# A change to a kernel

A Trainium2 kernel in Tile. Each change is traced through the code before it is run; then its result is given, and at the end why.

## The inputs

From the reference program:

~~~python
D_MODEL = 1024
BATCH = 1
SEQ = 256
DEPTH = 1
CTX_LEN = 256
GRID_W = 64
D_CONV = 1024
CONV_W = 3
N_Q_HEADS = 8
N_KV_HEADS = 2
HEAD_DIM = 128
GROUP = N_Q_HEADS // N_KV_HEADS
ROPE_THETA = 10000.0
D_FF = 2816
Q_BLOCK = 128
EPS = 1e-6
N_MOD = 9
Q_W = N_Q_HEADS * HEAD_DIM
KV_W = N_KV_HEADS * HEAD_DIM
PIECE_WIDTHS = (D_CONV, D_CONV, D_CONV, Q_W, KV_W, KV_W, 2 * D_MODEL)
D_IN = int(sum(PIECE_WIDTHS))
SPLITS = tuple(int(s) for s in np.cumsum(PIECE_WIDTHS)[:-1])
DEPTH_2 = 2
CHUNK = 64
A_HEADS = 4
A_WIDTH = D_MODEL
A_HEAD_DIM = A_WIDTH // A_HEADS
CONV_WIDTH = 4
B_HEADS = 8
B_WIDTH = D_MODEL
B_HEAD_DIM = B_WIDTH // B_HEADS
SB_BLOCK = 128
POOL_WINDOWS = (2, 4, 8, 16)
C_GROUPS = len(POOL_WINDOWS)
C_WIDTH = 2 * D_MODEL
C_GROUP_DIM = C_WIDTH // C_GROUPS
N_EVEN = (DEPTH_2 + 1) // 2
N_ODD = DEPTH_2 // 2
EVEN_SPLITS = [A_WIDTH] * 5 + [A_HEADS] * 2 + [B_WIDTH] * 4
EVEN_IN = sum(EVEN_SPLITS)
EVEN_OUT = A_WIDTH + B_WIDTH
ODD_IN = 2 * C_WIDTH
def setup_inputs(seed=0):
    out = dict(first_inputs(seed))
    for name, value in second_inputs(seed + 1).items():
        if name != "x":
            out[name + "_2"] = value
    return out
def setup_inputs(seed=0):
    import zlib
    import numpy as np
    out = dict(_drawn_inputs(seed))
    spreads = {}
    factors = {'q_norm_g': 8.0,
     'k_norm_g': 8.0,
     'post_norm_g_2': 2.909,
     'bias_i_2': 64.0,
     'head_norm_g_2': 4.2}
    for name, (base, spread) in spreads.items():
        noise = np.random.default_rng([zlib.crc32(name.encode()), seed]).standard_normal(out[name].shape)
        drawn = base * np.exp(spread * noise) if base else spread * noise
        out[name] = __import__('jax').numpy.asarray(drawn.astype(out[name].dtype))
    for name, factor in factors.items():
        out[name] = (out[name] * factor).astype(out[name].dtype)
    return out
~~~

## The kernel

This version passes the check below. Parts that the changes do not touch are left out, as marked.

~~~python
from contextlib import ExitStack
import concourse.bass as bass
import concourse.tile as tile
from concourse import mybir
from concourse._compat import with_exitstack
from concourse.masks import make_identity
F32 = mybir.dt.float32
F32R = mybir.dt.float32r
AF = mybir.ActivationFunctionType
ALU = mybir.AluOpType
AX = mybir.AxisListType
P = 128
D = 1024
KC = D // P
T = 256
DFF = 2816
EPS = 1e-6
SPLIT = 512
@with_exitstack
def block_kernel(ctx: ExitStack, tc: tile.TileContext, a: dict, out: bass.AP):
    nc = tc.nc
    PE, ACT, DVE, POOL = nc.tensor, nc.scalar, nc.vector, nc.gpsimd
    cst = ctx.enter_context(tc.tile_pool(name="cst", bufs=1))
    wp = ctx.enter_context(tc.tile_pool(name="wp", bufs=3))
    bp = ctx.enter_context(tc.tile_pool(name="bp", bufs=42))
    tp = ctx.enter_context(tc.tile_pool(name="tp", bufs=12))
    sp = ctx.enter_context(tc.tile_pool(name="sp", bufs=4))
    pmm = ctx.enter_context(tc.tile_pool(name="pmm", bufs=4, space=bass.MemoryType.PSUM))
    pax = ctx.enter_context(tc.tile_pool(name="pax", bufs=4, space=bass.MemoryType.PSUM))
    def issue_behind(i, earlier):
        for e in earlier:
            tc.add_manual_dep(i.ins, e.ins.name,
                              mybir.DependencyInfo(mybir.DependencyClass.NoSync, mybir.DependencyReason.DATA),
                              reason="issue order")
        return i
    def mmt(name):
        return pmm.tile([P, 512], F32, tag="mm", name=name)
    def axt(name):
        return pax.tile([P, 512], F32, tag="ax", name=name)
    def tmp(name, tag=None):
        return tp.tile([P, 512], F32, tag="t", name=name)
    def big(name, dt=F32):
        return bp.tile([P, 512], dt, tag="B", name=name)
    def pair(t):
        return t.rearrange("p (j n) -> p j n", j=2)
    ident = cst.tile([P, P], F32, tag="ident", name="ident")
# ... lines 47 to 51 left out
    mhalf = cst.tile([P, 4], F32, tag="mhalf", name="mhalf")
# ... lines 53 to 56 left out
    POOL.affine_select(mask_le, ones, pattern=[[1, P]], compare_op=ALU.is_ge, fill=0.0, base=0, channel_multiplier=-1)
    POOL.affine_select(mask_lt, ones, pattern=[[1, P]], compare_op=ALU.is_gt, fill=0.0, base=0, channel_multiplier=-1)
    POOL.affine_select(gt_m, ones, pattern=[[-1, P]], compare_op=ALU.is_gt, fill=0.0, base=0, channel_multiplier=1)
# ... lines 60 to 62 left out
    def load_vec_rows(name, parts, eng=POOL):
        rows = sum(n for _, n in parts)
        raw = tmp("vraw_" + name)[:, 0:P]
        o = 0
        offs = []
        for src, n in parts:
# ... lines 69 to 73 left out
        ps = axt("pv_" + name)
# ... lines 75 to 80 left out
    raw0, n0, _ = load_vec_rows("s", [(v8(a["c"]), 8), (a["c_ctx"].rearrange("(k p) -> k p", p=P), 8)], ACT)
    raw1, n1, _ = load_vec_rows("a", [
        (v8(a["b_mod"]), 72), (v8(a["norm1_g"]), 8), (v8(a["norm2_g"]), 8), (v8(a["norm3_g"]), 8),
        (a["final_g"].rearrange("(k p) -> k p", p=P), 8)])
    sc = cst.tile([P, KC, 2], F32, tag="sc", name="sc")
    ps0 = axt("pv_s")
    PE.transpose(ps0[:, :n0], raw0[:n0, :], ident[:n0, :n0])
    ACT.activation(sc.rearrange("p k s -> p s k"), ps0[:, 0:16].rearrange("p (s k) -> p s k", s=2), AF.Silu)
    def wload(src, kn, ncol, name):
        raw = wp.tile([P, 2112], F32, tag="wr", name="wr_" + name)
        rv = raw[:, :kn * ncol].rearrange("p (k n) -> p k n", k=kn)
        i = nc.sync.dma_start(rv, src.rearrange("(k p) n -> p k n", p=P))
# ... lines 93 to 99 stand in the diff
        for k0 in range(0, kn, hk):
            m = min(hk, kn - k0)
            wh = wp.tile([P, 1024], F32R, tag="wh", name=f"wh{k0}_{name}", bufs=5)
            wl = wp.tile([P, 1024], F32R, tag="wl", name=f"wl{k0}_{name}", bufs=5)
            hv, lv = (t[:, :m * ncol].rearrange("p (k n) -> p k n", k=m) for t in (wh, wl))
# ... lines 105 to 119 stand in the diff
        PE.matmul(ps, lhsT=wh, rhs=xl, start=False, stop=False)
        PE.matmul(ps, lhsT=wl, rhs=xh, start=False, stop=stop)
    def fm_block(ps, w, kn, c, xs, first=True, last=True):
        for k in range(kn):
            mm3(ps, (w[k][0][:, c * P:(c + 1) * P], w[k][1][:, c * P:(c + 1) * P]), xs[k],
                first and k == 0, last and k == kn - 1)
    def fm_two(ps, w, kn, xs, c=0, first=True, last=True):
        for k in range(kn):
# ... lines 128 to 131 left out
    def tm_two(ps, w, kn, xs, first=True, last=True):
        for k in range(kn):
            xh, xl = xs[k]
            for t in range(2):
                s = slice(t * P, (t + 1) * P)
                mm3(ps[:, t * T:(t + 1) * T], (xh[:, s], xl[:, s]), w[k], first and k == 0 and t == 0,
                    last and k == kn - 1 and t == 1)
    def wcol(src, c0, n=256):
        return src[0, :, c0:c0 + n]
    mods = cst.tile([P, 2, 9, KC], F32, tag="mods", name="mods")
# ... lines 142 to 149 left out
    late, late_pool = [], []
    def mod01_load(u):
        q, c = u
        src = a["w_mod"][0].rearrange("(k p) n -> p k n", p=P)
        res = []
# ... lines 155 to 161 left out
        ps = axt(f"pm01_{q}{c}")
# ... lines 163 to 169 left out
    def mod01_col(u, row):
        q, c = u
        pt = axt(f"pmT_{q}{c}")
# ... lines 173 to 176 left out
    def mod01_acc(u, rv):
        q, c = u
        acc = big(f"macc01_{q}{c}")
# ... lines 180 to 188 left out
    def mod_sum(acc, nm, dst, bias, s=1):
        pt = axt(f"pmS{nm}")
# ... lines 191 to 194 left out
        src = red.rearrange("p (s c) -> p s c", s=s) if s > 1 else red
        DVE.tensor_tensor(dst, src, bias, ALU.add)
    def to_fm(src, nm):
        res = []
# ... lines 199 to 215 left out
    for s in range(2):
        for t in range(2):
            for hf in range(2):
                sq = tmp(f"sqi{s}{t}{hf}")
# ... lines 220 to 233 left out
    DVE.tensor_tensor(dg1.rearrange("p (t n) -> p t n", t=4), ident[:, None, :].broadcast_to([P, 4, P]),
                      r1c[:, :, None].broadcast_to([P, 4, P]), ALU.mult)
    prb1 = axt("prb1")
    PE.matmul(prb1, lhsT=ones, rhs=dg1, start=True, stop=True)
    r1b = big("r1b")
    ACT.copy(r1b, prb1)
    wa = wsplit(W1I[0, 0:512, 0:256], 4, 256, "f1a0", POOL)
    wb = wsplit(W1I[0, 0:512, DFF:DFF + 256], 4, 256, "f1b0", POOL)
    for u in U0[2:4]:
# ... lines 243 to 258 stand in the diff
                        mod_sum(acc[:, hf * 512:(hf + 1) * 512], f"{chunk}{s}{hf}", mods[:, s, chunk, c4],
                                bmod[:, chunk * KC + 4 * hf:chunk * KC + 4 * hf + 4])
            yield
    def sq_mean(res, nm, scale=None):
        acc = tmp(f"sqa_{nm}", "sqa")
        for q in range(4):
            dst = acc if q == 0 else tmp(f"sq_{nm}{q}", "sq")
            if scale is None:
                ACT.activation(dst, res[q], AF.Square)
            else:
                for j in range(2):
                    ACT.activation(dst[:, j * T:(j + 1) * T], res[q][:, j * T:(j + 1) * T], AF.Square,
                                   scale=scale[:, 2 * q + j:2 * q + j + 1])
# ... lines 272 to 275 left out
        ps = axt(f"psq_{nm}")
# ... lines 277 to 282 left out
        v = sp.tile([P, 2], F32, tag="rv", name=f"rv_{nm}")
# ... lines 284 to 291 left out
        ps = axt(f"prb_{nm}")
# ... lines 293 to 297 left out
        ps = rbc(rc, nm)
# ... lines 299 to 301 left out
    def gained(res, g, nm):
        xs = []
        for q in range(4):
# ... lines 305 to 308 left out
            xs += split_pair(h, nm, q)
        return xs
    def bc2(r):
        return r[:, None, :].broadcast_to([P, 2, T])
    def scale_plus_one(g, s, chunk, nm):
        G = sp.tile([P, KC], F32, tag="G", name=f"G_{nm}", bufs=4)
        DVE.scalar_tensor_tensor(G, mods[:, s, chunk, :], 1.0, g, ALU.add, ALU.mult)
        return G
# ... lines 317 to 324 stand in the diff
        xs = []
        for k in range(KC):
# ... lines 327 to 339 stand in the diff
        N = n * T
        parts = [(0, 6), (6, 6), (12, 6), (18, 4)]
        for f0, fn in parts:
            hs = []
            for g in range(fn // 2):
                c0 = (f0 + 2 * g) * P
                if first and f0 == 0 and g == 0:
# ... lines 347 to 350 left out
                if n == 2:
                    for j in range(2):
                        pa, pb = mmt(f"pa{nm}{c0}{j}"), mmt(f"pb{nm}{c0}{j}")
                        fm_block(pa, wa, KC, j, xs)
                        fm_block(pb, wb, KC, j, xs)
                        hs += [swi(pa, pb, f"{nm}{f0}{g}{j}")]
                else:
                    pa, pb = mmt(f"pa{nm}{c0}"), mmt(f"pb{nm}{c0}")
                    fm_two(pa, wa, KC, xs)
                    fm_two(pb, wb, KC, xs)
# ... lines 361 to 368 stand in the diff
            if n == 2 and f0 + fn == 22:
                ws = [wsplit(w_out[0, f0 * P:(f0 + fn) * P, g * 256:(g + 1) * 256], fn, 256, f"{nm}o{f0}_{g}")
                      for g in range(4)]
                for i, (res, s) in enumerate(streams):
                    for g in range(4):
                        ps = mmt(f"po{nm}{f0}{g}{s}")
                        fm_two(ps, ws[g], fn, [(H[:, i * T:(i + 1) * T], L[:, i * T:(i + 1) * T]) for H, L in hs])
# ... lines 376 to 382 left out
            for g in range(4):
                w = wsplit(w_out[0, f0 * P:(f0 + fn) * P, g * 256:(g + 1) * 256], fn, 256, f"{nm}o{f0}_{g}")
                if n == 2:
                    for j in range(2):
# ... lines 387 to 389 left out
                        for i, (res, s) in enumerate(streams):
                            d = res[g][:, j * T:(j + 1) * T]
                            DVE.scalar_tensor_tensor(d, ps[:, i * T:(i + 1) * T], gates[i][:, k:k + 1], d,
                                                     ALU.mult, ALU.add)
                else:
                    ps = mmt(f"po{nm}{f0}{g}")
                    fm_two(ps, w, fn, hs)
                    res = streams[0][0]
                    for j in range(2):
# ... lines 399 to 405 stand in the diff
        ACT.activation(s, pa, AF.Silu)
        h = tmp(f"sh_{nm}", "sh")
        DVE.tensor_tensor(h, s, pb, ALU.mult)
        H = big(f"hh_{nm}", F32R)
        L = big(f"hl_{nm}", F32R)
        split(H, L, h)
        return H, L
    def gate(s, chunk, f, nm):
        G = sp.tile([P, KC], F32, tag="gate", name=f"gate_{nm}", bufs=3)
# ... lines 415 to 417 left out
    xs = []
    pab = [mmt(f"pab{i}") for i in range(4)]
    for q in range(4):
        if q == 0:
            wa += wsplit(W1I[0, 512:1024, 0:256], 4, 256, "f1a0b", POOL)
            wb += wsplit(W1I[0, 512:1024, DFF:DFF + 256], 4, 256, "f1b0b", POOL)
        for u in U0[2 * q + 4:2 * q + 6]:
            mraw[u] = mod01_load(u)
        for k in range(2 * q, 2 * q + 2):
            G = sp.tile([P, 2], F32, tag="G1", name=f"G1{k}")
            DVE.tensor_scalar(G, mods[:, :, 1, k], 1.0, g1[:, k:k + 1], ALU.add, ALU.mult)
# ... lines 429 to 436 stand in the diff
                mod01_acc(u, mraw[u])
            else:
                mod01_col(u, mod01_mm(u, mraw[u]))
        for k in range(2 * q, 2 * q + 2):
            for i, (w, j) in enumerate(((wa, 0), (wb, 0), (wa, 1), (wb, 1))):
                mm3(pab[i], (w[k][0][:, j * P:(j + 1) * P], w[k][1][:, j * P:(j + 1) * P]), xs[k], k == 0, k == KC - 1)
    first = [swi(pab[0], pab[1], "f1f0"), swi(pab[2], pab[3], "f1f1")]
    raw2, n2, _ = load_vec_rows("b", [
# ... lines 445 to 455 left out
    raw3, n3, _ = load_vec_rows("c", [(v8(a["pool_scale_2"]), 16)])
# ... lines 457 to 470 left out
    for _ in sd:
        pass
    W1 = a["w_in"]
# ... lines 474 to 477 left out
    for nm in ("q", "k"):
# ... lines 479 to 482 left out
        POOL.tensor_tensor(ct, cs_[:, 0], gb[:, None, :].broadcast_to([P, 2, P]), ALU.mult)
# ... lines 484 to 486 left out
        for j in range(2):
            for b in range(2):
                POOL.tensor_tensor(o5[:, j, :, b, :], s5[:, j, :, b, :], g4[:, :, 1 - b, :], ALU.mult)
        rope[nm] = (ct, st, gb)
# ... lines 491 to 499 stand in the diff
        POOL.tensor_tensor(r, s2, mhalf[:, 0:4], ALU.pow)
        n = tmp(f"hn_{nm}", "nt")
        DVE.tensor_tensor(n.rearrange("p (h d) -> p h d", h=4), ps.rearrange("p (h d) -> p h d", h=4),
                          r[:, :, None].broadcast_to([P, 4, P]), ALU.mult)
        ct, st, gb = rope[which]
        for i, t in enumerate(rtok):
            sl = slice(i * nh * P, (i + 1) * nh * P)
            src = n[:, sl].rearrange("p (h d) -> p h d", h=nh)
            d = dst[:, sl].rearrange("p (h d) -> p h d", h=nh)
            if t is None:
                DVE.tensor_tensor(d, src, gb[:, None, :].broadcast_to([P, nh, P]), ALU.mult)
                continue
            u = tmp(f"hu_{nm}{i}", "nh")
            u4 = u[:, :nh * P].rearrange("p (h a b c) -> p h a b c", a=2, b=2, c=32)
            s4 = n[:, sl].rearrange("p (h a b c) -> p h a b c", a=2, b=2, c=32)
            stv = st[:, t].rearrange("p (a b c) -> p a b c", a=2, b=2)
            for b in range(2):
                for aa in range(2):
                    DVE.tensor_tensor(u4[:, :, aa, b, :], s4[:, :, aa, 1 - b, :],
                                      stv[:, aa, b, :][:, None, :].broadcast_to([P, nh, 32]), ALU.mult)
# ... lines 520 to 572 stand in the diff
            p = tmp(f"p{h}{t}", "sh")
# ... lines 574 to 586 stand in the diff
            osp[h], osp[h + 1] = [(oH[:, j * T:(j + 1) * T], oL[:, j * T:(j + 1) * T]) for j in range(2)]
        split(osp[h][0], osp[h][1], po[:, :T])
    def fm_pair(w_src, c0, xs, nm, kn=KC):
        w = wsplit(wcol(w_src, c0), kn, 256, nm)
# ... lines 591 to 604 stand in the diff
        for j in range(2):
            k = 2 * g + j
            uj, yj = u[:, j * T:(j + 1) * T], y[:, j * T:(j + 1) * T]
# ... lines 608 to 627 stand in the diff
        sg2 = tmp(f"sga{g}", "cg")
        ACT.activation(sg2, pg2, AF.Sigmoid)
        pm2 = fm_pair(a["w_branch_attn"], c0, osp, f"ba{g}")
        m2 = tmp(f"m2{g}", "y")
        DVE.tensor_tensor(m2, pm2, sg2, ALU.mult)
        DVE.tensor_tensor(m, m, m2, ALU.add)
        H = big(f"mh{g}", F32R)
        L = big(f"ml{g}", F32R)
# ... lines 636 to 638 left out
        ps = fm_pair(a["w_out"], g * 256, msp, f"wo{g}")
# ... lines 640 to 644 left out
    xs = mod_split(xl_, 0, g3, 6, 7, "n3")
    ffn(streams, xs, a["ffn2_w_in"], a["ffn2_w_out"], [gate(0, 8, 0.5, "f2")], "f2")
    fpg = sp.tile([P, KC], F32, tag="G", name="fpg")
    DVE.tensor_tensor(fpg, gfin, preg[:, 0, :], ALU.mult)
    xs = gained(xl_, fpg, "e")
# ... lines 650 to 652 left out
    t = sp.tile([P, 2], F32, tag="rt", name="m2s")
    DVE.tensor_tensor(t, rc1, rc1, ALU.mult)
    DVE.tensor_tensor(t, t, m2, ALU.mult)
    rt = rcol(t, "fin2")
# ... lines 657 to 664 left out
    def tm_pair(c0, nm, func=AF.Copy):
        w = wsplit(wcol(WE, c0), KC, 256, nm)
        ps = mmt("p" + nm)
# ... lines 668 to 674 stand in the diff
    nw = 264
    raw = wp.tile([P, KC * nw], F32, tag="wr", name="wr_vb0")
    rv = raw.rearrange("p (k n) -> p k n", k=KC)
    nc.sync.dma_start(rv[:, :, 0:256], wcol(WE, 7176).rearrange("(k p) n -> p k n", p=P))
    nc.sync.dma_start(rv[:, :, 256:264], wcol(WE, 5120, 8).rearrange("(k p) n -> p k n", p=P))
    w = []
    for k0 in (0, 4):
        wh = wp.tile([P, 4 * nw], F32R, tag="wh", name=f"wh_vb0{k0}", bufs=5)
        wl = wp.tile([P, 4 * nw], F32R, tag="wl", name=f"wl_vb0{k0}", bufs=5)
# ... lines 684 to 689 stand in the diff
        for t in range(2):
# ... lines 691 to 697 stand in the diff
            d = xl_[q][:, j * T:(j + 1) * T]
            if q == 0 and j == 0:
                r1 = rbc(rc1, "fin")
            DVE.scalar_tensor_tensor(d, d, gfin[:, 2 * q + j:2 * q + j + 1], r1, ALU.mult, ALU.mult)
    def stick_head(h, q_, k_, ob):
        g, j = h // 2, h % 2
        pz = axt(f"pz{h}")
        PE.matmul(pz[:, 0:T], lhsT=k_[:, 0:P], rhs=q_, start=True, stop=True)
        PE.matmul(pz[:, T:T + P], lhsT=k_[:, P:T], rhs=q_[:, P:T], start=True, stop=True)
# ... lines 707 to 733 stand in the diff
        if g:
            vb.append(tm_pair(7176 + g * 256, f"vb{g}"))
        ps = fm_pair(WE, 5128 + g * 256, xs, f"qb{g}")
        q_ = big(f"qbs{g}")
        DVE.scalar_tensor_tensor(pair(q_), pair(ps), SC, bc2(rtb), ALU.mult, ALU.mult)
        ps = fm_pair(WE, 6152 + g * 256, xs, f"kb{g}")
        k_ = big(f"kbs{g}")
        rmul(k_, ps)
        ob = big(f"osb{g}")
# ... lines 743 to 749 stand in the diff
        u = tmp(f"cu{g}")
        rmul(u, ps)
        acc = big(f"qk{g}")
        for j in range(2):
            k = 2 * g + j
            s, d = u[:, j * T:(j + 1) * T], acc[:, j * T:(j + 1) * T]
            ACT.activation(d, s, AF.Copy, scale=cqk[:, 3, k:k + 1])
            for tap in (2, 1, 0):
                sh = 3 - tap
# ... lines 759 to 768 stand in the diff
            PE.transpose(pgt[0:4, i * T + t * P:i * T + (t + 1) * P], gts[:, t, 4 * i:4 * i + 4], ident)
    gif = big("gif")
    gi, gf = gif[0:4, 0:T], gif[0:4, T:2 * T]
    DVE.tensor_scalar(gi, pgt[0:4, 0:T], bif[:, 0:1], None, ALU.add)
    DVE.tensor_scalar(gf, pgt[0:4, T:2 * T], bif[:, 1:2], None, ALU.add)
# ... lines 774 to 781 stand in the diff
    DVE.tensor_tensor_scan(Mrow, aa, zero4, 0.0, ALU.max, ALU.add)
    DVE.tensor_tensor(mt, bb, Mrow, ALU.add)
    ACT.activation(em, mt, AF.Exp, scale=-1.0)
    ps = axt("pgc")
    for i, src in enumerate((aa, em)):
        for t in range(2):
            PE.transpose(ps[:, (2 * i + t) * 4:(2 * i + t + 1) * 4], src[:, t * P:(t + 1) * P], ident[0:4, 0:4])
    gcol = sp.tile([P, 2, 2, 4], F32, tag="gc", name="gc", bufs=1)
    DVE.tensor_copy(gcol, ps[:, 0:16].rearrange("p (i t h) -> p i t h", i=2, t=2))
    wts = []
    for h in range(4):
        pm = axt(f"pM{h}")
        PE.matmul(pm[:, :T], lhsT=sel[:, h, :], rhs=Mrow, start=True, stop=True)
# ... lines 795 to 807 stand in the diff
        split(H, L, y)
        dst.extend((H[:, j * T:(j + 1) * T], L[:, j * T:(j + 1) * T]) for j in range(2))
    def zgate(c0, nm):
# ... lines 811 to 817 stand in the diff
        pss = axt(f"pS{h}")
        kq = [(qk[4 + h][:, d * T:(d + 1) * T], qk[h][:, d * T:(d + 1) * T]) for d in range(2)]
        for d in range(2):
            PE.matmul(pss[:, 0:T], lhsT=kq[d][0][:, 0:P], rhs=kq[d][1], start=(d == 0), stop=(d == 1))
        for d in range(2):
            PE.matmul(pss[:, T:T + P], lhsT=kq[d][0][:, P:T], rhs=kq[d][1][:, P:T], start=(d == 0), stop=(d == 1))
        DVE.scalar_tensor_tensor(wts[h][:, 0:384], pss[:, 0:384], 1.0 / 16, wts[h][:, 0:384], ALU.mult, ALU.mult)
    oas = []
    def mlstm_head(h):
        st = wts[h]
        hh = tmp(f"hh{h}")
        sm = sp.tile([P, 8], F32, tag="sm", name=f"sm{h}", bufs=3)
        for t in range(2):
            pn = axt(f"pn{h}{t}")
            for s in range(t + 1):
                lt = st[:, t * P:(t + 1) * P] if s == 0 else st[:, T:T + P]
                PE.matmul(pn[:, 0:256], lhsT=lt, rhs=va[h][:, s * 256:(s + 1) * 256], start=(s == 0), stop=(s == t))
            for s in range(t + 1):
                lt = st[:, t * P:(t + 1) * P] if s == 0 else st[:, T:T + P]
                PE.matmul(pn[:, 256:384], lhsT=lt, rhs=ones, start=(s == 0), stop=(s == t))
            DVE.tensor_scalar(sm[:, t:t + 1], pn[:, 256:257], -1.0, gcol[:, 1, t, h:h + 1], ALU.mult, ALU.max)
            DVE.tensor_scalar(sm[:, t:t + 1], pn[:, 256:257], sm[:, t:t + 1], None, ALU.max)
            DVE.reciprocal(sm[:, 2 + t:3 + t], sm[:, t:t + 1])
            DVE.scalar_tensor_tensor(hh[:, t * 256:(t + 1) * 256], pn[:, 0:256], sm[:, 2 + t:3 + t],
                                     oas[h][:, t * 256:(t + 1) * 256], ALU.mult, ALU.mult)
            sq = tmp(f"hsq{h}{t}")
# ... lines 844 to 849 stand in the diff
            DVE.tensor_scalar(v, v, sm[:, 6 + t:7 + t], None, ALU.mult)
            for d in range(2):
                PE.transpose(pt[:, d * T + t * P:d * T + (t + 1) * P], v[:, d * P:(d + 1) * P], ident)
        return pt
    def mlstm_out(h, pt, z):
        y = tmp(f"ya{h}")
        for d in range(2):
            DVE.scalar_tensor_tensor(y[:, d * T:(d + 1) * T], pt[:, d * T:(d + 1) * T], hng[:, 2 * h + d:2 * h + d + 1],
                                     z[:, d * T:(d + 1) * T], ALU.mult, ALU.mult)
        silu_mul_split(yas, y, f"a{h}")
# ... lines 860 to 867 stand in the diff
        DVE.tensor_tensor(y, osb[g], z, ALU.mult)
        silu_mul_split(ybs, y, f"b{g}")
    WO = a["w_out_ab_2"]
    pso = [mmt(f"pwo{g}") for g in range(4)]
    for half, ys in ((0, yas), (1, ybs)):
        for g in range(4):
            w = wsplit(WO[0, half * 1024:(half + 1) * 1024, g * 256:(g + 1) * 256], KC, 256, f"wo{half}{g}")
            fm_two(pso[g], w, KC, ys, 0, half == 0, half == 1)
    gp = sp.tile([P, KC], F32, tag="G", name="gp")
    DVE.tensor_tensor(gp, preg[:, 1, :], postg[:, 0, :], ALU.mult)
    As, Bs, ys = [], [], []
    for q in range(4):
        A = big(f"oA{q}")
# ... lines 881 to 884 left out
    acc = tmp("sqa_po")
    for q in range(4):
# ... lines 887 to 891 left out
        for j in range(2):
            sl = slice(j * T, (j + 1) * T)
# ... lines 894 to 898 left out
    xs = []
# ... lines 900 to 912 left out
    for g in range(8):
        win = g // 2
        ps = fm_pair(WC, g * 256, xs, f"pp{g}")
# ... lines 916 to 918 left out
        pv = pair(p)
        for lv in range(win + 1):
            sh = 1 << lv
# ... lines 922 to 932 left out
        H = big(f"plh{g}", F32R)
        L = big(f"pll{g}", F32R)
# ... lines 935 to 937 left out
        ps = fm_pair(WC, 2048 + g * 256, xs, f"zz{g}")
# ... lines 939 to 942 left out
    ym = []
    for g in range(4):
        w = wsplit(a["pool_w_2"][0, g], 4, 512, f"pw{g}")
        for i in range(2):
# ... lines 947 to 953 left out
            H = big(f"ymh{g}{i}", F32R)
            L = big(f"yml{g}{i}", F32R)
            split(H, L, y)
            ym += [(H[:, j * T:(j + 1) * T], L[:, j * T:(j + 1) * T]) for j in range(2)]
    x3 = [[big(f"x3{t}{hf}") for hf in range(2)] for t in range(2)]
    for t in range(2):
        for hf in range(2):
            ps = axt(f"px3{t}{hf}")
            for k in range(4):
                kk = 4 * hf + k
                PE.transpose(ps[:, k * P:(k + 1) * P],
                             xl_[kk // 2][:, (kk % 2) * T + t * P:(kk % 2) * T + (t + 1) * P], ident)
            ACT.copy(x3[t][hf], ps)
    pgb = [big(f"pgb{hf}") for hf in range(2)]
# ... lines 968 to 994 stand in the diff
        'head_norm_g_2', 'w_out_ab_2', 'w_in_c_2', 'pool_w_2', 'pool_scale_2', 'w_out_c_2']
_OUTS = [((1, 256, 1024), 'float32')]
def _tables():
# ... lines 998 to 1021 left out
    data = {n: _np.ascontiguousarray(inputs[n]) for n in _INS}
# ... lines 1023 to 1032 left out
~~~

## The check

Each version is built for the chip and then run in the instruction-level simulator with its race detector on. The run must end, and the outputs must be finite and agree with the reference within bounds. A version can fail by a data race, a semaphore race, a deadlock, NaN or inf, wrong values, a read of memory that it has not written, or a refusal by the build. The simulator fills memory that was never written with NaN and refuses most reads of bytes that still belong to an earlier tile. Tile gives a tile its slot at its first write; tiles of one tag take their slots in the order in which the code first writes them, while other ready work may be reordered; a deadlock over slots is found when the kernel is built.

## Change 1, to the kernel above

~~~diff
--- before.py
+++ after.py
@@ -93,7 +93,7 @@
         if len(late) == 4 * KC:
             issue_behind(i, late[-1:])
         return raw, rv
-    def wsplit(src, kn, ncol, name, eng=DVE):
+    def wsplit(src, kn, ncol, name, eng=DVE, behind=None):
         _, rv = wload(src, kn, ncol, name)
         res = []
         hk = 1024 // ncol
@@ -105,15 +105,17 @@
             st = max(1, SPLIT // ncol)
             for i in range(0, m, st):
                 e = min(m, i + st)
-                ACT.copy(hv[:, i:e], rv[:, k0 + i:k0 + e, :])
+                h = ACT.copy(hv[:, i:e], rv[:, k0 + i:k0 + e, :])
                 j = eng.tensor_tensor(lv[:, i:e], rv[:, k0 + i:k0 + e, :], hv[:, i:e].bitcast(F32), ALU.subtract)
+                if behind:
+                    issue_behind(h, behind[0:1])
+                    issue_behind(j, behind[1:2])
             res += [(hv[:, i, :], lv[:, i, :]) for i in range(m)]
             if eng is POOL:
                 late_pool.append(j)
         return res
     def split(dstH, dstL, src):
-        ACT.copy(dstH, src)
-        DVE.tensor_tensor(dstL, src, dstH.bitcast(F32), ALU.subtract)
+        return ACT.copy(dstH, src), DVE.tensor_tensor(dstL, src, dstH.bitcast(F32), ALU.subtract)
     def mm3(ps, w, x, start, stop):
         (wh, wl), (xh, xl) = w, x
         PE.matmul(ps, lhsT=wh, rhs=xh, start=start, stop=False)
@@ -243,16 +245,15 @@
         mraw[u] = mod01_load(u)
     def mod_gen(chunk, both):
         accs = [tp.tile([P, 1024], F32, tag="b4", name=f"macc{s}_{chunk}", bufs=2) for s in range(2 if both else 1)]
-        for q in range(4):
-            raw, rv = wload(a["w_mod"][0, q * 256:(q + 1) * 256, chunk * D:(chunk + 1) * D], 2, 1024, f"m{chunk}_{q}")
-            for j in range(2):
-                k = 2 * q + j
-                for s, acc in enumerate(accs):
-                    if k == 0:
-                        issue_behind(DVE.tensor_scalar(acc, rv[:, j, :], sc[:, k, s:s + 1], None, ALU.mult), [startup])
-                    else:
-                        DVE.scalar_tensor_tensor(acc, rv[:, j, :], sc[:, k, s:s + 1], acc, ALU.mult, ALU.add)
-            if q == 3:
+        for k in range(KC):
+            w = wp.tile([P, 1024], F32, tag="wm", name=f"wm{chunk}_{k}", bufs=3)
+            issue_behind(nc.sync.dma_start(w, a["w_mod"][0, k * P:(k + 1) * P, chunk * D:(chunk + 1) * D]), late[-1:])
+            for s, acc in enumerate(accs):
+                if k == 0:
+                    issue_behind(DVE.tensor_scalar(acc, w, sc[:, k, s:s + 1], None, ALU.mult), [startup])
+                else:
+                    DVE.scalar_tensor_tensor(acc, w, sc[:, k, s:s + 1], acc, ALU.mult, ALU.add)
+            if k == KC - 1:
                 for s, acc in enumerate(accs):
                     for hf in range(2):
                         c4 = slice(4 * hf, 4 * hf + 4)
@@ -317,8 +318,9 @@
     def mod_block(H, L, x, r, G, S, nm):
         u = tmp(f"mu_{nm}")[:, :T]
         DVE.scalar_tensor_tensor(u, x, G, r, ALU.mult, ALU.mult)
-        ACT.activation(H, u, AF.Identity, bias=S)
-        return DVE.scalar_tensor_tensor(L, u, S, H.bitcast(F32), ALU.add, ALU.subtract)
+        h = ACT.activation(H, u, AF.Identity, bias=S)
+        return h, DVE.scalar_tensor_tensor(L, u, S, H.bitcast(F32), ALU.add, ALU.subtract)
+    tail = []
     def mod_split(res, s, g, sh, scl, nm):
         r = rsq(sq_mean(res, nm), nm)
         G = scale_plus_one(g, s, scl, nm)
@@ -327,13 +329,14 @@
             if k % 2 == 0:
                 H, L = big(f"xh_{nm}{k}", F32R), big(f"xl_{nm}{k}", F32R)
             j = slice((k % 2) * T, (k % 2 + 1) * T)
-            mod_block(H[:, j], L[:, j], res[k // 2][:, j], r, G[:, k:k + 1], mods[:, s, sh, k:k + 1], f"{nm}{k}")
+            tail[:] = mod_block(H[:, j], L[:, j], res[k // 2][:, j], r, G[:, k:k + 1], mods[:, s, sh, k:k + 1],
+                                f"{nm}{k}")
             xs.append((H[:, j], L[:, j]))
         return xs
     def split_pair(h, nm, q):
         H = big(f"xh_{nm}{q}", F32R)
         L = big(f"xl_{nm}{q}", F32R)
-        split(H, L, h)
+        tail[:] = split(H, L, h)
         return [(H[:, j * T:(j + 1) * T], L[:, j * T:(j + 1) * T]) for j in range(2)]
     def ffn(streams, xs, w_in, w_out, gates, nm, side=None, first=None, after=None):
         n = len(streams)
@@ -361,8 +364,7 @@
                     H, L = swi(pa, pb, f"{nm}{f0}{g}")
                     hs += [(H[:, j * T:(j + 1) * T], L[:, j * T:(j + 1) * T]) for j in range(2)]
                 if side:
-                    next(side, None)
-                    if f0 == 0:
+                    for _ in range(5 if f0 == 0 else 6):
                         next(side, None)
             if side and f0 == 0:
                 next(side, None)
@@ -399,7 +401,7 @@
                         d = res[g][:, j * T:(j + 1) * T]
                         DVE.scalar_tensor_tensor(d, ps[:, j * T:(j + 1) * T], gates[0][:, 2 * g + j:2 * g + j + 1], d,
                                                  ALU.mult, ALU.add)
-                if side:
+                for _ in range(0 if side else 0):
                     next(side, None)
     def swi(pa, pb, nm):
         s = tmp(f"sw_{nm}", "sw")
@@ -429,8 +431,8 @@
             H, L = big(f"xh1{k}", F32R), big(f"xl1{k}", F32R)
             for i, (res, s) in enumerate(streams):
                 sl = slice(i * T, (i + 1) * T)
-                startup = mod_block(H[:, sl], L[:, sl], res[k // 2][:, (k % 2) * T:(k % 2 + 1) * T], r1b[:, sl],
-                                    G[:, s:s + 1], mods[:, s, 0, k:k + 1], f"n1{k}{s}")
+                _, startup = mod_block(H[:, sl], L[:, sl], res[k // 2][:, (k % 2) * T:(k % 2 + 1) * T], r1b[:, sl],
+                                       G[:, s:s + 1], mods[:, s, 0, k:k + 1], f"n1{k}{s}")
             xs.append((H, L))
         for u in U0[2 * q + 2:2 * q + 4]:
             if u in on_dve:
@@ -491,9 +493,9 @@
     xsl, xsc = xsp[0], xsp[1]
     def head_norm_rope(ps, which, nh, rtok, nm, dst):
         sq = tmp(f"hsq_{nm}", "sq")
-        ACT.activation(sq, ps, AF.Square)
         ss = sp.tile([P, 4], F32, tag="ss4", name=f"ss_{nm}", bufs=4)
-        DVE.tensor_reduce(ss, sq.rearrange("p (h d) -> p h d", h=4), AX.X, ALU.add)
+        for h in range(4):
+            ACT.activation(sq[:, h * P:(h + 1) * P], ps[:, h * P:(h + 1) * P], AF.Square, accum_out=ss[:, h:h + 1])
         s2 = sp.tile([P, 4], F32, tag="s24", name=f"s2_{nm}", bufs=4)
         DVE.tensor_scalar(s2, ss, 1.0 / 128, EPS, ALU.mult, ALU.add)
         r = sp.tile([P, 4], F32, tag="r4", name=f"r4_{nm}", bufs=4)
@@ -520,53 +522,50 @@
             DVE.tensor_tensor(d, src, ct[:, t][:, None, :].broadcast_to([P, nh, P]), ALU.mult)
             DVE.tensor_tensor(dst[:, sl], dst[:, sl], u[:, :nh * P], ALU.add)
     qT = [None] * 8
-    for g in range(4):
+    def q_tile(g):
         wq = wsplit(wcol(W1, 3072 + g * 256), KC, 256, f"wq{g}")
         ps = mmt(f"pq{g}")
         tm_two(ps, wq, KC, xsl)
         qr = tmp(f"qr{g}", "sw")
         head_norm_rope(ps, "q", 2, [0, 1], f"q{g}", qr)
+        yield
         pt = axt(f"pqT{g}")
         for h in range(2):
             for t in range(2):
                 PE.transpose(pt[:, h * T + t * P:h * T + (t + 1) * P],
                              qr[:, t * 256 + h * P:t * 256 + (h + 1) * P], ident)
-        q = big(f"qT{g}", F32)
-        ACT.copy(q, pt)
-        for h in range(2):
-            qT[2 * g + h] = q[:, h * T:(h + 1) * T]
-    wk = wsplit(wcol(W1, 4096), KC, 256, "wk")
-    kT = [big(f"kT{i}") for i in range(2)]
-    krs = []
-    for half in (0, 1):
+        qT[2 * g:2 * g + 2] = split_pair(pt, "q", g)
+        yield
+    kT = [[big(f"kT{n}{i}", F32R) for n in "hl"] for i in range(2)]
+    krs = [None, None]
+    vs = []
+    def k_half(half, w):
         ps = mmt(f"pk{half}")
-        tm_two(ps, wk, KC, xsc if half else xsl)
+        tm_two(ps, w, KC, xsc if half else xsl)
         kr = big(f"kr{half}", F32)
-        head_norm_rope(ps, "k", 2, [0, 1] if half == 0 else [None, None], f"k{half}", kr)
-        krs.insert(0, kr)
-    for kv in range(2):
-        ps = axt(f"pkT{kv}")
-        for i in range(2):
-            for j in range(2):
-                PE.transpose(ps[:, (2 * i + j) * P:(2 * i + j + 1) * P],
-                             krs[i][:, (2 * j + kv) * P:(2 * j + kv + 1) * P], ident)
-        ACT.copy(kT[kv], ps)
-    wv = wsplit(wcol(W1, 4352), KC, 256, "wv")
-    vs = []
-    for half in (0, 1):
+        head_norm_rope(ps, "k", 2, [None, None] if half else [0, 1], f"k{half}", kr)
+        krs[1 - half] = kr
+    def k_turn():
+        for kv in range(2):
+            ps = axt(f"pkT{kv}")
+            for i in range(2):
+                for j in range(2):
+                    PE.transpose(ps[:, (2 * i + j) * P:(2 * i + j + 1) * P],
+                                 krs[i][:, (2 * j + kv) * P:(2 * j + kv + 1) * P], ident)
+            split(kT[kv][0], kT[kv][1], ps)
+    def v_half(half, w):
         ps = mmt(f"pvv{half}")
-        tm_two(ps, wv, KC, xsc if half else xsl)
-        v = big(f"v{half}", F32)
-        ACT.copy(v, ps)
-        vs[0:0] = [v[:, 0:256], v[:, 256:512]]
+        tm_two(ps, w, KC, xsc if half else xsl)
+        vs[0:0] = split_pair(ps, "v", half)
     osp = [None] * 8
     SC = float(P) ** -0.5
     def attn_head(h):
         kv = h // 4
-        pT = tp.tile([P, 4, T], F32, tag="b4", name=f"pT{h}", bufs=2)
+        pT = [tp.tile([P, 4, T], F32R, tag="b4", name=f"pT{n}{h}", bufs=2) for n in "hl"]
+        ps_ = []
         for t in range(2):
             ps = axt(f"ps{h}{t}")
-            PE.matmul(ps, lhsT=qT[h][:, t * P:(t + 1) * P], rhs=kT[kv], start=True, stop=True)
+            mm3(ps, tuple(v[:, t * P:(t + 1) * P] for v in qT[h]), kT[kv], True, True)
             mx = sp.tile([P, 4], F32, tag="mx", name=f"mx{h}{t}", bufs=4)
             DVE.tensor_reduce(mx[:, 0:1], ps, AX.X, ALU.max)
             DVE.tensor_scalar(mx[:, 1:2], mx[:, 0:1], -SC, None, ALU.mult)
@@ -574,13 +573,17 @@
             ACT.activation(p, ps, AF.Exp, bias=mx[:, 1:2], scale=SC, accum_out=mx[:, 2:3])
             DVE.reciprocal(mx[:, 3:4], mx[:, 2:3])
             DVE.tensor_scalar(p, p, mx[:, 3:4], None, ALU.mult)
+            ps_.append(p)
+        yield
+        for t, p in enumerate(ps_):
             pt = axt(f"ppt{h}{t}")
             for l in range(4):
                 PE.transpose(pt[:, l * P:(l + 1) * P], p[:, l * P:(l + 1) * P], ident)
-            DVE.tensor_copy(pT[:, :, t * P:(t + 1) * P], pt.rearrange("p (l t) -> p l t", l=4))
+            split(*(v[:, :, t * P:(t + 1) * P] for v in pT), pt.rearrange("p (l t) -> p l t", l=4))
+        yield
         po = axt(f"po{h}")
         for l in range(4):
-            PE.matmul(po[:, :T], lhsT=vs[l][:, kv * P:(kv + 1) * P], rhs=pT[:, l, :], start=(l == 0), stop=(l == 3))
+            mm3(po[:, :T], tuple(v[:, kv * P:(kv + 1) * P] for v in vs[l]), tuple(v[:, l, :] for v in pT), l == 0, l == 3)
         if h % 2 == 0:
             oH = big(f"oH{h}", F32R)
             oL = big(f"oL{h}", F32R)
@@ -591,14 +594,13 @@
         ps = mmt("p" + nm)
         fm_two(ps, w, kn, xs)
         return ps
-    ysp = []
-    for g in range(4):
-        c0 = g * 256
-        pc = fm_pair(W1, 1024 + c0, xsl, f"cg{g}")
+    def cg_part(g):
+        pc = fm_pair(W1, 1024 + g * 256, xsl, f"cg{g}")
         cgs = tmp(f"cgs{g}", "cg")
         ACT.copy(cgs, pc)
-        attn_head(2 * g)
-        pv = fm_pair(W1, 2048 + c0, xsl, f"vc{g}")
+        return cgs
+    def vc_part(g, cgs):
+        pv = fm_pair(W1, 2048 + g * 256, xsl, f"vc{g}")
         u = tmp(f"u{g}", "u")
         DVE.tensor_tensor(u, pv, cgs, ALU.mult)
         y = tmp(f"y{g}", "y")
@@ -608,20 +610,54 @@
             DVE.tensor_scalar(yj, uj, cw[:, 1, k:k + 1], None, ALU.mult)
             DVE.scalar_tensor_tensor(yj[:, 1:], uj[:, :T - 1], cw[:, 0, k:k + 1], yj[:, 1:], ALU.mult, ALU.add)
             DVE.scalar_tensor_tensor(yj[:, :T - 1], uj[:, 1:], cw[:, 2, k:k + 1], yj[:, :T - 1], ALU.mult, ALU.add)
-        pb = fm_pair(W1, c0, xsl, f"bg{g}")
+        return y
+    def bg_part(g, y):
+        pb = fm_pair(W1, g * 256, xsl, f"bg{g}")
         DVE.tensor_tensor(y, pb, y, ALU.mult)
         H = big(f"yh{g}", F32R)
         L = big(f"yl{g}", F32R)
         split(H, L, y)
-        ysp += [(H[:, j * T:(j + 1) * T], L[:, j * T:(j + 1) * T]) for j in range(2)]
-        attn_head(2 * g + 1)
+        ysp.extend((H[:, j * T:(j + 1) * T], L[:, j * T:(j + 1) * T]) for j in range(2))
+    running = []
+    def step(new=None):
+        if new is not None:
+            running.append(new)
+        for r in list(running):
+            if next(r, 0) == 0:
+                running.remove(r)
+    ysp = []
+    q0 = q_tile(0)
+    next(q0)
+    wk = wsplit(wcol(W1, 4096), KC, 256, "wk")
+    k_half(0, wk)
+    k_half(1, wk)
+    wv = wsplit(wcol(W1, 4352), KC, 256, "wv")
+    v_half(0, wv)
+    v_half(1, wv)
+    next(q0)
+    k_turn()
+    for g in range(4):
+        cgs = cg_part(g)
+        step(attn_head(2 * g))
+        y = vc_part(g, cgs)
+        step()
+        if g < 3:
+            qg = q_tile(g + 1)
+            next(qg)
+        step()
+        bg_part(g, y)
+        step(attn_head(2 * g + 1))
+        if g < 3:
+            next(qg)
     msp = []
     for g in range(4):
         c0 = g * 256
         pg = fm_pair(W1, 4608 + c0, xsl, f"gc{g}")
+        step()
         sg = tmp(f"sgc{g}", "cg")
         ACT.activation(sg, pg, AF.Sigmoid)
         pm = fm_pair(a["w_branch_conv"], c0, ysp, f"bc{g}")
+        step()
         m = tmp(f"m{g}", "u")
         DVE.tensor_tensor(m, pm, sg, ALU.mult)
         pg2 = fm_pair(W1, 5632 + c0, xsl, f"ga{g}")
@@ -668,7 +704,9 @@
         tm_two(ps, w, KC, xs)
         o = big("o" + nm)
         for t in range(2):
-            ACT.activation(o[:, t * T:(t + 1) * T], ps[:, t * T:(t + 1) * T], func, scale=rt[:, t:t + 1])
+            i = ACT.activation(o[:, t * T:(t + 1) * T], ps[:, t * T:(t + 1) * T], func, scale=rt[:, t:t + 1])
+            if func != AF.Copy:
+                issue_behind(i, exps)
         return o
     def rmul(o, ps):
         DVE.tensor_tensor(pair(o), pair(ps), bc2(rtb), ALU.mult)
@@ -684,6 +722,7 @@
         split(wh, wl, raw[:, k0 * nw:(k0 + 4) * nw])
         w += [(wh[:, i * nw:(i + 1) * nw], wl[:, i * nw:(i + 1) * nw]) for i in range(4)]
     vb = [big("vb0")]
+    vb0_act = []
     gts = sp.tile([P, 2, 8], F32, tag="gts", name="gts", bufs=1)
     psv = [mmt(f"pvb0{t}") for t in range(2)]
     for k in range(KC):
@@ -691,7 +730,7 @@
             xh, xl = xs[k]
             mm3(psv[t][:, :nw], (xh[:, t * P:(t + 1) * P], xl[:, t * P:(t + 1) * P]), w[k], k == 0, k == KC - 1)
     for t in range(2):
-        ACT.activation(vb[0][:, t * T:(t + 1) * T], psv[t][:, 0:256], AF.Copy, scale=rt[:, t:t + 1])
+        vb0_act.append(ACT.activation(vb[0][:, t * T:(t + 1) * T], psv[t][:, 0:256], AF.Copy, scale=rt[:, t:t + 1]))
         DVE.tensor_scalar(gts[:, t, :], psv[t][:, 256:264], rt[:, t:t + 1], None, ALU.mult)
     for q in range(4):
         for j in range(2):
@@ -707,27 +746,33 @@
         z = pz[:, 0:384]
         az = tmp(f"az{h}")[:, 0:384]
         ACT.activation(az, z, AF.Abs)
-        ACT.activation(az, az, AF.Exp, scale=-1.0)
-        ACT.activation(az, az, AF.Ln, bias=1.0)
+        issue_behind(ACT.activation(az, az, AF.Exp, scale=-1.0), [ln_set])
+        issue_behind(ACT.activation(az, az, AF.Ln, bias=1.0), [ln_set])
         ls = tmp(f"ls{h}")[:, 0:384]
         DVE.scalar_tensor_tensor(ls, z, 0.0, az, ALU.min, ALU.subtract)
         l1 = tmp(f"l1{h}")
         DVE.tensor_tensor(l1[:, 0:384], ls, z, ALU.subtract)
         for c in (0, T):
             DVE.tensor_tensor(l1[:, c:c + P], l1[:, c:c + P], mask_lt, ALU.mult)
+        yield
         pa = axt(f"paf{h}")
         PE.matmul(pa[:, 0:T], lhsT=gt_m, rhs=l1[:, 0:T], start=True, stop=False)
         PE.matmul(pa[:, P:T], lhsT=ones, rhs=l1[:, T:T + P], start=False, stop=True)
         PE.matmul(pa[:, T:T + P], lhsT=gt_m, rhs=l1[:, T:T + P], start=True, stop=True)
         A = tmp(f"A{h}")
         DVE.tensor_tensor(A[:, 0:384], ls, pa[:, 0:384], ALU.add)
-        ACT.activation(A[:, 0:384], A[:, 0:384], AF.Exp)
+        exps.append(issue_behind(ACT.activation(A[:, 0:384], A[:, 0:384], AF.Exp), [ln_set]))
         for c in (0, T):
             DVE.tensor_tensor(A[:, c:c + P], A[:, c:c + P], mask_lt, ALU.mult)
+        yield
         po = axt(f"pob{h}")
         PE.matmul(po[:, 0:T], lhsT=vb[g][:, j * P:(j + 1) * P], rhs=A[:, 0:T], start=True, stop=False)
         PE.matmul(po[:, P:T], lhsT=vb[g][:, 256 + j * P:256 + (j + 1) * P], rhs=A[:, T:T + P], start=False, stop=True)
         ACT.copy(ob, po[:, :T])
+    def stick_step():
+        step(stick_head(*pend.pop(0)) if pend else None)
+    ln_set = issue_behind(ACT.preload_act_table_set("natural_log_exp_and_others"), vb0_act)
+    exps = []
     osb = []
     pend = []
     for g in range(4):
@@ -743,7 +788,7 @@
         osb.append(ob)
         pend += [(2 * g + j, q_[:, j * T:(j + 1) * T], k_[:, j * T:(j + 1) * T], ob[:, j * T:(j + 1) * T]) for j in range(2)]
         if g:
-            stick_head(*pend.pop(0))
+            stick_step()
     qk = []
     for g in range(8):
         ps = fm_pair(WE, g * 256, xs, f"qk{g}")
@@ -759,10 +804,7 @@
                 DVE.scalar_tensor_tensor(d[:, sh:], s[:, :T - sh], cqk[:, tap, k:k + 1], d[:, sh:],
                                          ALU.mult, ALU.add)
         qk.append(acc)
-        if pend:
-            stick_head(*pend.pop(0))
-    while pend:
-        stick_head(*pend.pop(0))
+        stick_step()
     pgt = axt("pgt")
     for i in range(2):
         for t in range(2):
@@ -774,8 +816,8 @@
     ts = [big(f"gr{i}") for i in range(4)]
     ab, ex, lf, bb, aa, mt, em, Mrow = (ts[i // 2][0:4, (i % 2) * T:(i % 2 + 1) * T] for i in range(8))
     ACT.activation(ab, gf, AF.Abs)
-    ACT.activation(ex, ab, AF.Exp, scale=-1.0)
-    ACT.activation(ab, ex, AF.Ln, bias=1.0)
+    issue_behind(ACT.activation(ex, ab, AF.Exp, scale=-1.0), [ln_set])
+    issue_behind(ACT.activation(ab, ex, AF.Ln, bias=1.0), [ln_set])
     DVE.scalar_tensor_tensor(lf, gf, 0.0, ab, ALU.min, ALU.subtract)
     DVE.tensor_tensor_scan(bb, lf, zero4, 0.0, ALU.add, ALU.add)
     DVE.tensor_tensor(aa, gi, bb, ALU.subtract)
@@ -795,13 +837,16 @@
         wt = big(f"wt{h}")
         DVE.tensor_scalar(wt[:, 0:T], pm[:, 0:T], gcol[:, 0, 0, h:h + 1], 0.0, ALU.subtract, ALU.max)
         DVE.tensor_scalar(wt[:, T:T + P], pm[:, P:T], gcol[:, 0, 1, h:h + 1], 0.0, ALU.subtract, ALU.max)
-        ACT.activation(wt[:, 0:384], wt[:, 0:384], AF.Exp, scale=-1.0)
+        exps.append(issue_behind(ACT.activation(wt[:, 0:384], wt[:, 0:384], AF.Exp, scale=-1.0), [ln_set]))
         for c in (0, T):
             DVE.tensor_tensor(wt[:, c:c + P], wt[:, c:c + P], mask_le, ALU.mult)
         wts.append(wt)
-    va = [tm_pair(2048 + g * 256, f"va{g}") for g in range(4)]
+    va = []
+    for g in range(4):
+        va.append(tm_pair(2048 + g * 256, f"va{g}"))
+        stick_step()
     for g in range(8):
-        ACT.activation(qk[g], qk[g], AF.Silu)
+        issue_behind(ACT.activation(qk[g], qk[g], AF.Silu), exps)
     yas, ybs = [], []
     def silu_mul_split(dst, y, nm):
         H, L = big(f"yh{nm}", F32R), big(f"yl{nm}", F32R)
@@ -811,7 +856,7 @@
         ps = fm_pair(WE, c0, xs, nm)
         z = big("s" + nm)
         rmul(z, ps)
-        ACT.activation(z, z, AF.Silu)
+        issue_behind(ACT.activation(z, z, AF.Silu), exps)
         return z
     sts = []
     for h in range(4):
@@ -844,6 +889,8 @@
             ACT.activation(sq[:, 0:256], hh[:, t * 256:(t + 1) * 256], AF.Square, accum_out=sm[:, 4 + t:5 + t])
         DVE.tensor_scalar(sm[:, 4:6], sm[:, 4:6], 1.0 / 256, EPS, ALU.mult, ALU.add)
         POOL.tensor_tensor(sm[:, 6:8], sm[:, 4:6], mhalf[:, 0:2], ALU.pow)
+        return hh, sm
+    def mlstm_turn(h, hh, sm):
         pt = axt(f"phT{h}")
         for t in range(2):
             v = hh[:, t * 256:(t + 1) * 256]
@@ -860,8 +907,9 @@
     for g in range(4):
         oas.append(tm_pair(3072 + g * 256, f"oa{g}", AF.Sigmoid))
     for g in range(4):
+        hh, sm = mlstm_head(g)
         z = zgate(4096 + g * 256, f"za{g}")
-        mlstm_out(g, mlstm_head(g), z)
+        mlstm_out(g, mlstm_turn(g, hh, sm), z)
     for g in range(4):
         z = zgate(8200 + g * 256, f"zb{g}")
         y = tmp(f"yb{g}")
@@ -968,27 +1016,39 @@
     for hf in range(2):
         late_dma(pgb[hf], a["post_norm_g_2"][1:2, hf * 512:(hf + 1) * 512].broadcast_to([P, 512]))
     WOC = a["w_out_c_2"]
-    pso = [mmt(f"pwc{g}") for g in range(4)]
+    pso = [mmt(f"pwc{g}") for g in range(4)] + [axt("pwc4")]
+    pst = [[pso[g][:, t * T:(t + 1) * T] for t in range(2)] for g in range(3)] + [[pso[3][:, :T], pso[4][:, :T]]]
     yt = [[big(f"yt{t}{hf}") for hf in range(2)] for t in range(2)]
     sst = sp.tile([P, 2, 4], F32, tag="sst", name="sst", bufs=1)
+    def part(g, t):
+        c = slice((g % 2) * 256, (g % 2 + 1) * 256)
+        sq = tmp(f"sqt{g}{t}")
+        ACT.activation(sq[:, :T], pst[g][t], AF.Square, accum_out=sst[:, t, g:g + 1])
+        DVE.tensor_tensor(yt[t][g // 2][:, c], pst[g][t], pgb[g // 2][:, c], ALU.mult)
     for half in range(2):
+        xs = ym[8 * half:8 * half + 8]
         for g in range(4):
             w = wsplit(WOC[0, half * 1024:(half + 1) * 1024, g * 256:(g + 1) * 256], KC, 256, f"woc{half}{g}")
-            tm_two(pso[g], w, KC, ym[8 * half:8 * half + 8], half == 0, half == 1)
-            if half == 1:
-                c = slice((g % 2) * 256, (g % 2 + 1) * 256)
-                for t in range(2):
-                    sq = tmp(f"sqt{g}{t}")
-                    ACT.activation(sq[:, :T], pso[g][:, t * T:(t + 1) * T], AF.Square, accum_out=sst[:, t, g:g + 1])
-                    DVE.tensor_tensor(yt[t][g // 2][:, c], pso[g][:, t * T:(t + 1) * T], pgb[g // 2][:, c], ALU.mult)
-    rf = sp.tile([P, 2], F32, tag="rf", name="rf", bufs=1)
-    DVE.tensor_reduce(rf, sst, AX.X, ALU.add)
-    DVE.tensor_scalar(rf, rf, 1.0 / D, EPS, ALU.mult, ALU.add)
-    POOL.tensor_tensor(rf, rf, mhalf[:, 0:2], ALU.pow)
-    for t in range(2):
-        for hf in range(2):
-            DVE.scalar_tensor_tensor(yt[t][hf], yt[t][hf], rf[:, t:t + 1], x3[t][hf], ALU.mult, ALU.add)
-            nc.sync.dma_start(out[0, t * P:(t + 1) * P, hf * 512:(hf + 1) * 512], yt[t][hf])
+            if g < 3:
+                tm_two(pso[g], w, KC, xs, half == 0, half == 1)
+                if half == 1:
+                    part(g, 0)
+                    part(g, 1)
+                continue
+            for t in range(2):
+                for k in range(KC):
+                    mm3(pst[3][t], tuple(v[:, t * P:(t + 1) * P] for v in xs[k]), w[k], half == 0 and k == 0,
+                        half == 1 and k == KC - 1)
+                if half == 0:
+                    continue
+                part(3, t)
+                rf = sp.tile([P, 1], F32, tag="rf", name=f"rf{t}", bufs=2)
+                DVE.tensor_reduce(rf, sst[:, t], AX.X, ALU.add)
+                DVE.tensor_scalar(rf, rf, 1.0 / D, EPS, ALU.mult, ALU.add)
+                POOL.tensor_tensor(rf, rf, mhalf[:, 0:1], ALU.pow)
+                for hf in range(2):
+                    DVE.scalar_tensor_tensor(yt[t][hf], yt[t][hf], rf, x3[t][hf], ALU.mult, ALU.add)
+                    nc.sync.dma_start(out[0, t * P:(t + 1) * P, hf * 512:(hf + 1) * 512], yt[t][hf])
 _INS = ['x', 'c', 'ctx', 'c_ctx', 'w_mod', 'b_mod', 'norm1_g', 'norm2_g', 'norm3_g', 'ffn1_w_in', 'ffn1_w_out', 'w_in',
         'conv_w', 'q_norm_g', 'k_norm_g', 'w_branch_conv', 'w_branch_attn', 'w_out', 'ffn2_w_in', 'ffn2_w_out',
         'final_g', 'pre_norm_g_2', 'post_norm_g_2', 'w_in_ab_2', 'conv_qk_2', 'bias_i_2', 'bias_f_2',
~~~

### Trace

1. Hunks in order.
- `wsplit` gains `behind`; `split` returns its two instructions.
- `mod_gen` loads one [128,1024] tile per k in tag `wm` (bufs=3) and yields per k.
- `mod_block` returns a pair; `tail` is a list; `split_pair` and `mod_split` store into it.
- `ffn` steps `side` 5 or 6 times per g, and no longer in the output loop.
- Startup unpacks `_, startup`.
- `head_norm_rope` sums squares with `accum_out`.
- q, k, v and the probabilities become F32R high/low pairs (tags B and b4); attention becomes generators driven by `step`.
- `tm_pair`, `zgate`, Silu, Exp and Ln gain issue-order edges; `ln_set` is a table preload.
- `stick_head` is a generator; `mlstm_head` is cut in two.
- The tail uses `pso` plus one `ax` bank, with `rf` per t.

2. `behind`: no printed call passes it, so `if behind:` is false. `split` evaluates `ACT.copy` before the DVE subtract, left to right, so high precedes low as before.

3. `mod_gen`. `a["w_mod"][0, k * P:(k + 1) * P, ...]` is 128x1024, matching `w`. k=0 writes `acc`, k=1..7 accumulate, k=7 runs `mod_sum`, then yields. Old unit: 4 yields per chunk; new: 8. Does the first gate still arrive before the output of part 0? Old: 2x2+1=5 steps of two rows, 10 rows (g=0 of part 0 takes `first` and steps nothing). New: 5x2+1=11 rows, one whole chunk and three rows. With side stepped at 2,3,3,2 values of g the new total is at most 11+6x8=59 rows; the old one, by the last output block, was about (5+8+12)x2=50. At the end of part 1 old had 5+4+3=12 steps (24 rows), new 11+18=29; new is never behind. `for _ in sd: pass` drains any rest. The composition of `sd` is left out, but more progress at each point cannot expose an unwritten `mods`.

4. Slots here: `accs` takes both b4 slots for one chunk when `both` is true, as before. Each `wm` tile is read by at most two DVE instructions and freed. `late[-1:]` names an instruction already traced, so the edge points backwards. `[startup]` needs one instruction; `_, startup = mod_block(...)` gives the DVE one.

5. SBUF space: `wm` adds 3x4096=12288 bytes if the tag is new (lines of `mod01_load` are left out). Printed pools: wr 25344, wh and wl 40960, wm 12288, B 86016, t 24576, b4 8192; sum 197376. The Trainium skill gives about 208 KiB usable, leaving about 15,500 for `cst` and `sp`. Printed members (ident, masks, mods, small columns) take a few KiB, but many are left out, so the total cannot be formed. This remains a risk without a finding.

6. `head_norm_rope`: four Square activations each read 128 columns of `ps` and write `ss[:, h:h+1]`; h=0..3 fills all four columns before `s2` reads `ss`. ScalarE may read PSUM and has an accumulator output. `sq` is never read, harmless.

7. q, k, v values. `qT[2 * g:2 * g + 2] = split_pair(pt, "q", g)`: pt puts head h at h*T, and split_pair's j slices columns j*T, so j equals h. `krs[1 - half]`: half 1 (context) to index 0, as `insert(0)` did. `vs[0:0]` yields context tiles first, likewise. `split(kT[kv][0], kT[kv][1], ps)` reads PSUM as one VectorE input, the other is SBUF: legal. `mm3` unpacks `kT[kv]` as a two-item list. The omitted low-times-low product is tiny, so the sharpened logits should still agree.

8. Order of generators. q0: first `next` does projection and rope, second the transposes, before `step(attn_head(0))`. qg is finished by `next(qg)` at the end of each g<3, before head 2g+2. Trips: g=0: A0 stage 1, stage 2, stage 3; A1 stage 1. g=1: first step A1 stage 2, A2 stage 1; second A1 stage 3 then A2 stage 2; third A2 stage 3; then A3 stage 1. g=3 ends with A7 stage 1. In the merge, `step()` after `gc0` gives A7 stage 2, after `bc0` stage 3, before `ba0` reads `osp`. A yield returns None, and `None == 0` is false, so only finished generators leave `running`.

9. Could b4 deadlock, with two tiles per head and two slots? A1 stage 3 reads its pair before A2 stage 2 first writes, since `running` is walked oldest first. At g=0 A0 finishes before A1 starts. That closes it.

10. Tag B, 42 slots. After v: xl_ 4, xsl 8, xsc 8, kT 4, kr 2, v 4, qT 2 = 32. At `bg_part(3)`: xl_ 4, xsl 8, kT 2, v 4, qT 2, o 8, y 8 = 36. In the merge: xl_ 4, xsl 8, o 8, y 8, m 8 = 36. Rope tables, if in B, are dead after q_tile(3). Tag t: y, qr, sq, n, hu and at most four p stay under 12. Each PSUM tile of a generator is read out before that generator yields.

11. Sticks. pend holds 2,3,4,5 after g=0..3; heads start at g=1,2,3 and qk0..qk4, so head 7 runs stage 3 at qk6. No head is lost and `pend` is empty before the gates. `osb` is read long after. `ls` and `l1` live one step, A one step: about six temporaries at once. `vb[g]` exists by stage 3.

12. Issue edges: `exps` and `ln_set` are bound before any call that uses them. Every Silu or Sigmoid follows the final append (wt, h=3), so the edges point backwards and form no cycle. The Trainium skill says exp and ln share `natural_log_exp_and_others`. How the builder treats the preload call is not shown.

13. `mlstm_turn` receives `hh, sm` from its own head; `sm[:, 6 + t]` is written by the POOL pow before the return. Only `zgate` intervenes.

14. Tail. For g<3, `tm_two` shares a bank with start only at t=0, as before. For g=3, t=0 uses `pso[3]`, t=1 uses `pwc4`: separate banks, each started at half 0, k=0, so reading t=0 while t=1 multiplies hits another bank. `sst[:, t]` has columns 0..2 from earlier parts and 3 from `part(3, t)`; both halves of `yt[t]` are written by then. `rf` is [128,1], matching `mhalf[:, 0:1]`.

15. Weighing: no printed line yields a fault. The riskiest new access is the pT pair in two b4 slots, closed by `for r in list(running)` running the older head first. The unseen space total and the preload call are the remaining doubts. A pass is the forecast.

Verdict before the run: it passes the check (chance of passing: 84 in 100).

### Result

The version passed the check.

## Why change 1 passed

A near version read memory that it had not written, or went out of bounds:

~~~text
RuntimeError: Attempt to read data for sbuf tensor oH6_5223 (id: 744) accessed memory that's potentially conflicting with
  - xl_n210_3471 (line 43, id: 526)
~~~

From that version to this one:

~~~diff
--- before.py
+++ after.py
@@ -535,10 +535,7 @@
                 PE.transpose(pt[:, h * T + t * P:h * T + (t + 1) * P],
                              qr[:, t * 256 + h * P:t * 256 + (h + 1) * P], ident)
-        q = big(f"qT{g}", F32)
-        ACT.copy(q, pt)
-        for h in range(2):
-            qT[2 * g + h] = q[:, h * T:(h + 1) * T]
+        qT[2 * g:2 * g + 2] = split_pair(pt, "q", g)
         yield
-    kT = [big(f"kT{i}") for i in range(2)]
+    kT = [[big(f"kT{n}{i}", F32R) for n in "hl"] for i in range(2)]
     krs = [None, None]
     vs = []
@@ -556,20 +553,18 @@
                     PE.transpose(ps[:, (2 * i + j) * P:(2 * i + j + 1) * P],
                                  krs[i][:, (2 * j + kv) * P:(2 * j + kv + 1) * P], ident)
-            ACT.copy(kT[kv], ps)
+            split(kT[kv][0], kT[kv][1], ps)
     def v_half(half, w):
         ps = mmt(f"pvv{half}")
         tm_two(ps, w, KC, xsc if half else xsl)
-        v = big(f"v{half}", F32)
-        ACT.copy(v, ps)
-        vs[0:0] = [v[:, 0:256], v[:, 256:512]]
+        vs[0:0] = split_pair(ps, "v", half)
     osp = [None] * 8
     SC = float(P) ** -0.5
     def attn_head(h):
         kv = h // 4
-        pT = tp.tile([P, 4, T], F32, tag="b4", name=f"pT{h}", bufs=2)
+        pT = [tp.tile([P, 4, T], F32R, tag="b4", name=f"pT{n}{h}", bufs=2) for n in "hl"]
         ps_ = []
         for t in range(2):
             ps = axt(f"ps{h}{t}")
-            PE.matmul(ps, lhsT=qT[h][:, t * P:(t + 1) * P], rhs=kT[kv], start=True, stop=True)
+            mm3(ps, tuple(v[:, t * P:(t + 1) * P] for v in qT[h]), kT[kv], True, True)
             mx = sp.tile([P, 4], F32, tag="mx", name=f"mx{h}{t}", bufs=4)
             DVE.tensor_reduce(mx[:, 0:1], ps, AX.X, ALU.max)
@@ -585,9 +580,9 @@
             for l in range(4):
                 PE.transpose(pt[:, l * P:(l + 1) * P], p[:, l * P:(l + 1) * P], ident)
-            DVE.tensor_copy(pT[:, :, t * P:(t + 1) * P], pt.rearrange("p (l t) -> p l t", l=4))
+            split(*(v[:, :, t * P:(t + 1) * P] for v in pT), pt.rearrange("p (l t) -> p l t", l=4))
         yield
         po = axt(f"po{h}")
         for l in range(4):
-            PE.matmul(po[:, :T], lhsT=vs[l][:, kv * P:(kv + 1) * P], rhs=pT[:, l, :], start=(l == 0), stop=(l == 3))
+            mm3(po[:, :T], tuple(v[:, kv * P:(kv + 1) * P] for v in vs[l]), tuple(v[:, l, :] for v in pT), l == 0, l == 3)
         if h % 2 == 0:
             oH = big(f"oH{h}", F32R)
@@ -663,4 +658,5 @@
         ACT.activation(sg, pg, AF.Sigmoid)
         pm = fm_pair(a["w_branch_conv"], c0, ysp, f"bc{g}")
+        step()
         m = tmp(f"m{g}", "u")
         DVE.tensor_tensor(m, pm, sg, ALU.mult)
~~~

The riskiest place is the tail of the staggered attention. `attn_head` runs in three pieces, and only the last writes `osp`. Head 7 runs its first piece at the final `step(attn_head(2 * g + 1))`. In the merge loop, the `step()` after `gc0` runs its second piece and the `step()` after `bc0` its third. That third piece executes `split(osp[h][0], osp[h][1], po[:, :T])` before `ba0` reads `osp` in `fm_pair(a["w_branch_attn"], c0, osp, f"ba{g}")`.

The near version lacked the `step()` after `bc0`. Head 7 would then have finished only after `gc1`, one trip late. `osp[7]` already existed, because head 6 made it as the second half of `oH6` and `oL6`. So no Python error arose, and `ba0` was traced ahead of the write to that half. Tile orders conflicting accesses as the code traces them and does not supply a missing earlier write. The message fits: a read of `oH6` meets bytes of `xl_n210`, an earlier tile. The reading instruction is not named; `ba0` is likely. The rule, from the task's check description, is that most reads of bytes still belonging to an earlier tile are refused; the order comes from the code. The other differing lines change operand precision and do not move that read. Chip behaviour: not run.

The trace in hindsight. The forecast was right. Step 8 decided it, placing head 7's third piece "after bc0 stage 3, before ba0 reads `osp`".

Step 3 is false in "new is never behind": after part 0's output loop the old code had run 9 steps, 18 rows, against 11; after part 1's it had 32 against 29.

Step 5 is false in "wh and wl 40960": the `vb0` tiles are `4 * nw` = 1056 floats, so the two tags take 42240 bytes, the sum is 198656 and about 14,200 remain.

Steps 3, 5 and 10 lean on left-out lines, and step 7's agreement was a guess. The pass settles for this build and simulator run that space sufficed, the preload call was accepted, and values agreed.

To carry over. When straight-line work becomes stepped generators, count the steps from each generator's start to the first read of its output, especially for the last one started. A view made by an earlier generator can hide that its own half is not yet written.
